# Two modulated transformer layers with indexed and causal attention and feed-forward

A Trainium2 kernel in Tile, and a series of changes to it. Each change is traced through the code, then its result is given.

The kernel runs two transformer layers over 256 tokens, the first with an index-selected top-64 attention mask, the second with a plain causal mask. Weights stream from HBM into `raw` tiles, are split into a high and a low F32R part by ScalarE and VectorE, and are multiplied on TensorE into PSUM tiles of the tags `acc` and `bank`. `Tail` scales each projection, sums squares per token and gets inverse square roots through `rsqrt_cols`; `cross` then adds to the residual, normalises, transposes, and feeds the first two groups of the next projection while the last projection closes. Modulation tiles are multiplied in the background, at a rate set by `pace` and `tick`. The framework generates the semaphores from the recorded reads and writes, and a tile waits for a slot of its tag until an earlier tile's last reader is done.

## The inputs

The reference program's inputs, by name, type and shape:

~~~text
x: float32 [1, 256, 2048]
c: float32 [1, 2048]
positions: int32 [1, 256]
a_w_in: float32 [1, 2048, 4176]
a_w_o: float32 [1, 2048, 2048]
b_w_in: float32 [1, 2048, 6144]
b_w_o: float32 [1, 2048, 2048]
ada_w: float32 [2, 2048, 12288]
ada_b: float32 [2, 12288]
norm_g: float32 [2, 4, 2048]
ffn_w_in: float32 [2, 2048, 11264]
ffn_w_out: float32 [2, 5632, 2048]
~~~

## The kernel

This version passes the check below.

~~~python
from contextlib import ExitStack
import numpy as np
import concourse.bass as bass
import concourse.tile as tile
from concourse import mybir
F32 = mybir.dt.float32
F32R = mybir.dt.float32r
I32 = mybir.dt.int32
AF = mybir.ActivationFunctionType
ALU = mybir.AluOpType
AX = mybir.AxisListType
D = 2048
S = 256
P = 128
KT = D // P
DEPTH = 2
N_HEADS = 16
HD = 128
ROT = 32
KV = 4
IH = 16
ID = 64
IROT = 16
TOPK = 64
DFF = 5632
FT = DFF // P
CUTS = (0, 8, 15, 22)
EPS = 1e-6
APART = 4
THETA = 500000.0
QSCALE = float(HD ** -0.5)
ISCALE = float(IH ** -0.5 * ID ** -0.5)
NEG = -3.0e38
RS = 9.0 / 64.0
GONE = -3.4e38
TWO_PI_HI = 6.28125
TWO_PI_MID = float(np.float32(2 * np.pi - 6.28125).view(np.uint32).__and__(np.uint32(0xFFFFE000)).view(np.float32))
TWO_PI_LO = float(np.float32(2 * np.pi - 6.28125 - TWO_PI_MID))
INV_2PI = float(np.float32(1.0 / (2 * np.pi)))
ROUND_MAGIC = 12582912.0
PI_SAFE = 3.1415925
def trunk(ctx, tc, xT, xn, c, c_cols, pos, consts, mod_b, gains, ada, ada_rows, a_small, a_in, a_o, b_in, b_o, f_in, f_out, out):
    nc = tc.nc
    V, A, T, G = nc.vector, nc.scalar, nc.tensor, nc.gpsimd
    one = ctx.enter_context(tc.tile_pool(name="one", bufs=1))
    blk = ctx.enter_context(tc.tile_pool(name="blk", bufs=20))
    wp = ctx.enter_context(tc.tile_pool(name="wp", bufs=4))
    tmp = ctx.enter_context(tc.tile_pool(name="tmp", bufs=4))
    sm = ctx.enter_context(tc.tile_pool(name="sm", bufs=3))
    psum = ctx.enter_context(tc.tile_pool(name="psum", bufs=5, space=bass.MemoryType.PSUM))
    dram = ctx.enter_context(tc.tile_pool(name="dram", bufs=1, space=bass.MemoryType.DRAM))
    psum_a = ctx.enter_context(tc.tile_pool(name="psum_a", bufs=3, space=bass.MemoryType.PSUM))
    def big(dt=F32, shape=(P, 2, 512)):
        return blk.tile(list(shape), dt, tag="blk", name="blk")
    def t2(shape=(P, 2, 256), dt=F32):
        return tmp.tile(list(shape), dt, tag="t2", name="t2")
    def t1(w=S):
        return tmp.tile([P, w], F32, tag="t1", bufs=8, name="t1")
    def soft(shape):
        return tmp.tile(shape, F32, tag="soft", bufs=3, name="soft")
    def bank():
        return psum_a.tile([P, 512], F32, tag="bank", name="bank")
    def acc():
        return psum.tile([P, 512], F32, tag="acc", name="acc")
    c_b = one.tile([P, D], F32, name="c_b")
    c_row = wp.tile([P, D], F32, tag="ada", bufs=2, name="ada")
    nc.sync.dma_start(c_row[0:1, :], c)
    ones_m = one.tile([P, P], F32, name="ones_m")
    V.memset(ones_m, 1.0 / D)
    x_tile = one.tile([P, KT * S], F32, name="x")
    x = x_tile.rearrange("p (k s) -> p k s", k=KT)
    x_tok = x_tile.rearrange("p (t d) -> p t d", t=2)
    for j in range(0, KT, 4):
        nc.sync.dma_start(x[:, j:j + 4, :], xT[:, j:j + 4, :])
    for i in range(4):
        cb = acc()
        T.matmul(cb, ones_m[0:1, :], c_row[0:1, 512 * i:512 * i + 512], start=True, stop=True)
        A.activation(c_b[:, 512 * i:512 * i + 512], cb, AF.Silu, scale=float(D))
    modraw = one.tile([P, DEPTH * 6 * KT], F32, name="modraw")
    modlate = one.tile([P, 2 * KT], F32, name="modlate")
    def small_inputs():
        modb = one.tile([P, DEPTH * 6 * KT], F32, name="modb")
        nc.sync.dma_start(modb, mod_b)
        gain = one.tile([P, DEPTH * 4 * KT], F32, name="gain")
        nc.sync.dma_start(gain, gains)
        cst = one.tile([P, 4], F32, name="cst")
        nc.sync.dma_start(cst, consts)
        c_col = one.tile([P, KT], F32, name="c_col")
        nc.sync.dma_start(c_col, c_cols)
        A.activation(c_col, c_col, AF.Silu)
        return modb, gain, cst, c_col
    jp = t2((P, P))
    G.iota(jp, pattern=[[1, P]], base=0, channel_multiplier=-1, allow_small_or_imprecise_dtypes=True)
    ident = one.tile([P, P], F32, name="ident")
    V.tensor_scalar(ident, jp, 0.0, None, op0=ALU.is_equal)
    scaled_ident = one.tile([P, P], F32, name="scaled_ident")
    V.tensor_scalar(scaled_ident, ident, RS, None, op0=ALU.mult)
    tri1 = one.tile([P, S], F32, name="tri1")
    V.memset(tri1[:, :P], 0.0)
    tri = tri1[:, P:]
    V.tensor_scalar(tri, jp, 0.0, NEG, op0=ALU.is_gt, op1=ALU.mult)
    def rope_tables(col, cos_t, sin_t):
        posi = tmp.tile([P, S], I32, tag="t2", name="posi")
        nc.sync.dma_start(posi, pos.to_broadcast([P, S]))
        ang = t2((P, S))
        V.tensor_copy(ang, posi)
        V.tensor_scalar(ang, ang, cst[:, col:col + 1], None, op0=ALU.mult)
        n = t2((P, S))
        V.tensor_scalar(n, ang, INV_2PI, ROUND_MAGIC, op0=ALU.mult, op1=ALU.add)
        V.tensor_scalar(n, n, ROUND_MAGIC, None, op0=ALU.subtract)
        for part in (TWO_PI_HI, TWO_PI_MID, TWO_PI_LO):
            V.scalar_tensor_tensor(ang, n, -part, ang, op0=ALU.mult, op1=ALU.add)
        V.tensor_scalar(ang, ang, PI_SAFE, -PI_SAFE, op0=ALU.min, op1=ALU.max)
        A.activation(sin_t, ang, AF.Sin)
        A.activation(n, ang, AF.Sin, scale=0.5)
        V.tensor_mul(n, n, n)
        V.tensor_scalar(cos_t, n, -2.0, 1.0, op0=ALU.mult, op1=ALU.add)
        V.tensor_scalar(sin_t, sin_t, cst[:, col + 1:col + 2], None, op0=ALU.mult)
    def mod_col(layer, part, j):
        i = (layer * 6 + part) * KT + j
        return slice(i, i + 1)
    def ada_tile(layer, part, j):
        w = wp.tile([P, D], F32, tag="ada", bufs=2, name="ada")
        nc.sync.dma_start(w, ada[layer, part * KT + j])
        V.scalar_tensor_tensor(w, w, 1.0, c_b, op0=ALU.mult, op1=ALU.mult,
                               accum_out=modraw[:, mod_col(layer, part, j)])
    def ada_halves(part, j):
        for i, sums in enumerate((modraw, modlate)):
            w = big(F32, (P, D // 2))
            nc.sync.dma_start(w, ada[0, part * KT + j, :, i * (D // 2):(i + 1) * (D // 2)])
            V.scalar_tensor_tensor(w, w, 1.0, c_b[:, i * (D // 2):(i + 1) * (D // 2)], op0=ALU.mult, op1=ALU.mult,
                                   accum_out=sums[:, mod_col(0, part, j)])
    row_bank = []
    def ada_row_tile(layer, part, k):
        w = wp.tile([P, D], F32, tag="ada", bufs=2, name="ada")
        nc.sync.dma_start(w, ada_rows[k])
        if k == 0:
            row_bank.append(acc())
        b = row_bank[-1]
        for q in range(4):
            T.matmul(b[32 * q:32 * q + 32, :], c_col[:, k:k + 1].to_broadcast([P, 32]), w[:, 512 * q:512 * q + 512],
                     start=k == 0, stop=k == KT - 1, tile_position=(0, 32 * q))
        if k < KT - 1:
            return
        rows = t2((P, 512))
        A.activation(rows, b, AF.Copy)
        tb = bank()
        for i in range(4):
            T.transpose(tb[:, i * P:(i + 1) * P], rows[:, i * P:(i + 1) * P], ident)
        i = (layer * 6 + part) * KT
        V.tensor_copy(modraw[:, i:i + KT].rearrange("p (q i) -> p q i", q=4),
                      tb.rearrange("p (i q z) -> p q i z", i=4, q=4)[:, :, :, 0])
    class Pace:
        queue = []
        rate = 0.0
        due = 0.0
        ahead = False
    def ada_steps(n):
        for _ in range(min(n, len(Pace.queue))):
            fn, *args = Pace.queue.pop(0)
            fn(*args)
    def pace(parts, rate):
        assert not Pace.queue, len(Pace.queue)
        Pace.queue = [(ada_tile, layer_, p, j) for layer_, p in parts for j in range(KT)]
        Pace.rate, Pace.due = rate, 0.0
    def tick(dma):
        Pace.due += Pace.rate
        while Pace.due >= 1.0 and Pace.queue:
            Pace.due -= 1.0
            with tc.issue_after(dma.ins):
                ada_steps(1)
    def cols(t, layer, part, per):
        i = (layer * per + part) * KT
        return t[:, i:i + KT]
    def scale_cols(layer, part, norm):
        out = sm.tile([P, KT], F32, tag="cols", name="cols", bufs=8)
        V.tensor_add(out, cols(modraw, layer, part, 6), cols(modb, layer, part, 6))
        V.scalar_tensor_tensor(out, out, 1.0, cols(gain, layer, norm, 4), op0=ALU.add, op1=ALU.mult)
        return out
    def shift_cols(layer, part):
        out = sm.tile([P, KT], F32, tag="cols", name="cols", bufs=8)
        V.tensor_add(out, cols(modraw, layer, part, 6), cols(modb, layer, part, 6))
        return out
    def gate_cols(layer, part, norm):
        out = sm.tile([P, KT], F32, tag="cols", name="cols", bufs=8)
        V.tensor_add(out, cols(modraw, layer, part, 6), cols(modb, layer, part, 6))
        V.tensor_mul(out, out, cols(gain, layer, norm, 4))
        return out
    def row_of(col):
        b = bank()
        T.transpose(b[:KT, :P], col, ident)
        sb = sm.tile([KT, P], F32, tag="row", name="row", bufs=1)
        A.activation(sb, b[:KT, :P], AF.Copy, scale=RS)
        d = dram.tile([1, D], F32, tag="row", name="row_d", bufs=2)
        nc.sync.dma_start(d.rearrange("o (k p) -> (o k) p", p=P), sb)
        halves = [big(F32, (P, D // 2)) for _ in range(2)]
        for i, half in enumerate(halves):
            nc.sync.dma_start(half, d[:, i * (D // 2):(i + 1) * (D // 2)].to_broadcast([P, D // 2]))
        return [halves[g // 2][:, 512 * (g % 2):512 * (g % 2) + 512] for g in range(4)]
    def split(dst_hi, dst_lo, src):
        A.activation(dst_hi, src, AF.Copy)
        V.tensor_sub(dst_lo, src, dst_hi)
    def load_split(src, kk, width, own=False, after=None):
        raw = wp.tile([P, kk, width], F32, tag="raw", bufs=5, name="raw")
        dma = nc.sync.dma_start(raw, src)
        if own:
            hi, lo = (big(F32R, (P, kk, width)) for _ in range(2))
        else:
            hi = wp.tile([P, kk, width], F32R, tag="hi", bufs=4, name="hi")
            lo = wp.tile([P, kk, width], F32R, tag="lo", bufs=4, name="lo")
        if after:
            with tc.issue_after(after[0].ins):
                A.activation(hi, raw, AF.Copy)
            with tc.issue_after(after[1].ins):
                V.tensor_sub(lo, raw, hi)
        elif Pace.ahead:
            with tc.high_priority(offset=100):
                split(hi, lo, raw)
        else:
            split(hi, lo, raw)
        tick(dma)
        return hi, lo
    class Group:
        def __init__(self, srcs, kk, widths, hs, half=False, new=acc, lone=False):
            self.srcs, self.kk, self.widths, self.hs, self.half = srcs, kk, widths, hs, half
            self.lone = lone
            if half and lone:
                self.acc = [new()[:, :S] for _ in widths]
            elif half:
                self.banks = [new() for _ in widths[::2]]
                self.acc = [self.banks[i // 2][:w, (i % 2) * S:(i % 2 + 1) * S] for i, w in enumerate(widths)]
            else:
                self.acc = [new() for _ in widths]
            self.nk = kk * len(srcs)
        def part(self, i, fs, hi, lo):
            def each():
                for f in fs:
                    o = sum(self.widths[:f])
                    for r in range(self.kk):
                        k = i * self.kk + r
                        yield f, self.acc[f], self.widths[f], k, self.hs(k), hi[:, r, o:o + self.widths[f]], lo[:, r, o:o + self.widths[f]]
            def wide(ends):
                for f, a, w, k, h, w_hi, _ in each():
                    if (k == self.nk - 1) == ends:
                        T.matmul(a[:w, :], w_hi, h, start=k == 0, stop=k == self.nk - 1)
            if self.half:
                for f, a, w, k, h, w_hi, w_lo in each():
                    first = k == 0 and (self.lone or f % 2 == 0)
                    T.matmul(a, w_hi, h[:, :S], start=first, stop=False, skip_group_check=True)
                    T.matmul(a, w_hi, h[:, S:], start=False, stop=False, skip_group_check=True)
                for f, a, w, k, h, w_hi, w_lo in each():
                    T.matmul(a, w_lo, h[:, :S], start=False, stop=k == self.nk - 1, skip_group_check=True)
                return
            wide(False)
            for f, a, w, k, h, _, w_lo in each():
                T.matmul(a[:w, S:], w_lo, h[:, :S], start=False, stop=False)
            wide(True)
        def load(self, i, own=False, after=None):
            return load_split(self.srcs[i], self.kk, sum(self.widths), own, after)
        def step(self, i, halves=None):
            hi, lo = halves or self.load(i)
            self.part(i, range(len(self.widths)), hi, lo)
        def run(self, apart=1):
            n = len(self.srcs) - apart
            for i in range(n):
                self.step(i)
            last = [load_split(self.srcs[i], self.kk, sum(self.widths)) for i in range(n, n + apart)]
            for f in range(len(self.widths)):
                for i, (hi, lo) in enumerate(last):
                    self.part(n + i, [f], hi, lo)
            return self
    def evac(dst, g, f, scale=1.0):
        a, w = g.acc[f], g.widths[f]
        if g.half:
            A.activation(dst, a, AF.Copy, scale=scale)
            return
        r = t1()
        A.activation(r[:w], a[:w, S:], AF.Copy, scale=scale)
        if scale == 1.0:
            V.tensor_add(dst, a[:w, :S], r[:w])
        else:
            V.scalar_tensor_tensor(dst, a[:w, :S], scale, r[:w], op0=ALU.mult, op1=ALU.add)
    class TokenGroup:
        def __init__(self, srcs, kk, hs, new=(acc, acc)):
            self.srcs, self.kk, self.hs = srcs, kk, hs
            self.accs = [f() for f in new]
            self.nk = kk * len(srcs)
        def load(self, i, own=False, after=None):
            return load_split(self.srcs[i], self.kk, 512, own, after)
        def part(self, i, ts, hi, lo):
            for t in ts:
                for r in range(self.kk):
                    k = i * self.kk + r
                    h = self.hs(k)
                    for c in (0, S):
                        T.matmul(self.accs[t], h[:, c + t * P:c + (t + 1) * P], hi[:, r, :],
                                 start=k == 0 and c == 0, stop=False)
            for t in ts:
                for r in range(self.kk):
                    k = i * self.kk + r
                    T.matmul(self.accs[t], self.hs(k)[:, t * P:(t + 1) * P], lo[:, r, :],
                             start=False, stop=k == self.nk - 1)
        def step(self, i, halves=None):
            hi, lo = halves or self.load(i)
            self.part(i, range(2), hi, lo)
        def run(self, apart=0, waiting=()):
            n = len(self.srcs) - apart
            for i in range(n):
                self.step(i)
                while i == 1 and waiting:
                    waiting.pop(0)()
            self.left = [(i, *self.load(i)) for i in range(n, len(self.srcs))]
            return self
        def close(self, t):
            for i, hi, lo in self.left:
                self.part(i, [t], hi, lo)
        def out(self):
            v = big()
            for t in range(2):
                A.activation(v[:, t, :], self.accs[t], AF.Copy)
            return v
    def rsqrt_cols(v, n=2):
        y = sm.tile([P, n], F32, tag="ny", name="ny")
        z = sm.tile([P, n], F32, tag="nu", name="nu")
        m = sm.tile([P, n], F32, tag="nm", name="nm")
        V.tensor_scalar(y.bitcast(I32), v.bitcast(I32), -0.5, 1597463007.0, op0=ALU.mult, op1=ALU.add)
        V.tensor_scalar(m, v, RS, None, op0=ALU.mult)
        for w in (v, m):
            for t in range(n):
                c = slice(t, t + 1)
                V.scalar_tensor_tensor(z[:, c], y[:, c], w[:, c], y[:, c], op0=ALU.mult, op1=ALU.mult)
            V.scalar_tensor_tensor(z, z, -10.0 / 3.0, z, op0=ALU.add, op1=ALU.mult)
            V.scalar_tensor_tensor(y, z, 5.0, y, op0=ALU.add, op1=ALU.mult)
        return y
    def by_token(y):
        rb = bank()
        for t in range(2):
            T.matmul(rb[:, t * P:(t + 1) * P], y[:, t:t + 1].to_broadcast([P, P]), scaled_ident, start=True, stop=True)
        r = tmp.tile([P, S], F32, tag="r", bufs=1, name="r")
        A.activation(r, rb[:, :S], AF.Copy)
        return r
    def pick(ps, i):
        return ps.rearrange("p (t c) -> p t c", t=4)[:, 2 * i:2 * i + 2, 0]
    def sum_rows(ps, i, sq, start=True, stop=True):
        for t in range(2):
            T.matmul(ps[:, (2 * i + t) * P:(2 * i + t + 1) * P], sq[:, t * P:(t + 1) * P], ones_m,
                     start=start and t == 0, stop=stop and t == 1, skip_group_check=True)
    def bc(r, n):
        return r[:, None, :].to_broadcast([P, n, S])
    def x_norm():
        ps = bank()
        for j in range(0, KT, 2):
            sq = t2()
            A.activation(sq, x[:, j:j + 2, :], AF.Square)
            V.tensor_add(sq[:, 0, :], sq[:, 0, :], sq[:, 1, :])
            sum_rows(ps, 0, sq[:, 0, :], j == 0, j == KT - 2)
        v = sm.tile([P, 2], F32, tag="x2", bufs=1, name="x2")
        V.tensor_scalar(v, pick(ps, 0), EPS, None, op0=ALU.add)
        return by_token(rsqrt_cols(v)), v
    class Tail:
        def __init__(self, g_c, x2=None):
            self.row, self.x2, self.y = row_of(g_c), x2, None
            self.st = sm.tile([P, 6, 4], F32, tag="st", name="st", bufs=2)
            self.r1, self.r2 = [None] * 2, [None] * 2
        def take(self, g, grp, ts=(0, 1), kept=None):
            if self.y is None:
                self.y = kept or []
            if len(self.y) == g:
                self.y.append(big())
            for t in ts:
                self.one(g, t, grp.accs[t], kept)
            if g == 2:
                n = 2 if self.x2 is None else 6
                self.three = sm.tile([P, 6], F32, tag="three", name="three", bufs=2)
                V.tensor_reduce(self.three[:, :n], self.st[:, :n, 0:3], axis=AX.X, op=ALU.add)
                V.tensor_scalar(self.three[:, 0:2], self.three[:, 0:2], D * EPS, None, op0=ALU.add)
        def one(self, g, t, y, kept):
            out = self.y[g][:, t, :]
            if kept:
                s = t2((P, 512))
                V.tensor_add(s, y, out)
                y = s
            sums = [self.st[:, 2 * i + t, g:g + 1] for i in range(3)]
            A.activation(t2((P, 512)), y, AF.Square, accum_out=sums[0])
            V.tensor_mul(out, y, self.row[g])
            if self.x2 is not None:
                V.scalar_tensor_tensor(t2((P, 512)), out, 1.0, x_tok[:, t, 512 * g:512 * g + 512], op0=ALU.mult,
                                       op1=ALU.mult, accum_out=sums[1])
                A.activation(t2((P, 512)), out, AF.Square, accum_out=sums[2])
        def total(self, i, t, scale):
            v = sm.tile([P, 1], F32, tag="tot%d" % i, name="tot")
            n = 2 * i + t
            V.tensor_scalar(v, self.st[:, n, 3:4], self.three[:, n:n + 1], scale, op0=ALU.add, op1=ALU.mult)
            return v
        def norms(self, t):
            r1 = self.r1[t] = rsqrt_cols(self.total(0, t, 1.0 / D), 1)
            if self.x2 is None:
                return
            xy, gg = self.total(1, t, 2.0 / D), self.total(2, t, 1.0 / D)
            v = sm.tile([P, 1], F32, tag="nv", name="nv")
            V.scalar_tensor_tensor(v, gg, r1, xy, op0=ALU.mult, op1=ALU.add)
            V.scalar_tensor_tensor(v, v, r1, self.x2[:, t:t + 1], op0=ALU.mult, op1=ALU.add)
            V.tensor_scalar(v, v, EPS, None, op0=ALU.max)
            self.r2[t] = rsqrt_cols(v, 1)
        def add_to_x(self, t, f, w):
            xs = x_tok[:, t, f:f + w]
            y = self.y[f // 512][:, t, f % 512:f % 512 + w]
            V.scalar_tensor_tensor(xs, y, self.r1[t], xs, op0=ALU.mult, op1=ALU.add)
            return xs
        def finish(self, grp, kept):
            for t in range(2):
                grp.close(t)
                self.take(3, grp, [t], kept)
                self.norms(t)
                for g in range(4):
                    xs = self.add_to_x(t, 512 * g, 512)
                    nc.sync.dma_start(out[t * P:(t + 1) * P, 512 * g:512 * g + 512], xs)
    def cross(tail, last, kept, a_c, s_c, groups, squares):
        h = []
        gs = groups(lambda k: h[k // 2][:, k % 2, :])
        halves = [g.load(0, own=True) for g in gs]
        a_r = sm.tile([P, KT], F32, tag="cols", name="cols", bufs=8)
        V.tensor_scalar(a_r, a_c, RS, None, op0=ALU.mult)
        scaled = {}
        def unit(jj, t):
            w = 256 if jj < 2 else 512
            if w == 256 or jj % 2 == 0:
                xs = tail.add_to_x(t, 256 * jj, w)
                scaled[t] = t1() if w == 256 else t2((P, 512))
                A.activation(scaled[t], xs, AF.Copy, scale=tail.r2[t])
            b = bank()
            for i in range(2):
                c = P * i + (256 * jj) % w
                T.transpose(b[:, i * P:(i + 1) * P], scaled[t][:, c:c + P], ident)
            if t == 0:
                h.append(big(F32R))
            f = t1().rearrange("p (i s) -> p i s", i=2)
            for i in range(2):
                c = slice(2 * jj + i, 2 * jj + i + 1)
                V.tensor_scalar(f[:, i, :], b[:, i * P:(i + 1) * P], a_r[:, c], s_c[:, c], op0=ALU.mult, op1=ALU.add)
            split(h[jj][:, :, t * P:(t + 1) * P], h[jj][:, :, S + t * P:S + (t + 1) * P], f)
        def parts(jj, t):
            for g, hl in zip(gs, halves):
                g.part(jj, [t], *hl)
        for t in range(2):
            last.close(t)
            tail.take(3, last, [t], kept)
            tail.norms(t)
            unit(0, t)
            parts(0, t)
        for jj in range(1, KT // 2):
            halves = [g.load(jj) for g in gs]
            for t in range(2):
                unit(jj, t)
                parts(jj, t)
        x2 = None
        if squares:
            sx = sm.tile([P, 2, 4], F32, tag="sx", name="sx", bufs=1)
            for t in range(2):
                for g in range(4):
                    A.activation(t2((P, 512)), x_tok[:, t, 512 * g:512 * g + 512], AF.Square, accum_out=sx[:, t, g:g + 1])
            x2 = sm.tile([P, 2], F32, tag="x2", bufs=1, name="x2")
            V.tensor_reduce(x2, sx, axis=AX.X, op=ALU.add)
            V.tensor_scalar(x2, x2, 1.0 / D, EPS, op0=ALU.mult, op1=ALU.add)
        return h, gs, x2
    SWAP16 = [(i + 16) % 32 for i in range(32)]
    SWAP8 = [(i + 8) % 16 if i < 16 else i for i in range(32)]
    def rope_heads(t):
        q, s, u = t1(), t1(), t1()
        for j in range(4):
            A.activation(q[ROT * j:ROT * (j + 1), :], t[0:ROT, j, :], AF.Copy)
        V.stream_shuffle(out=s, in_=q, mask=SWAP16)
        V.tensor_mul(s, s, sin_q)
        V.tensor_mul(u, q, cos_q)
        V.tensor_add(u, u, s)
        for j in range(4):
            A.activation(t[0:ROT, j, :], u[ROT * j:ROT * (j + 1), :], AF.Copy)
    def rope_index(t, m):
        s = t2()[:, :m, :]
        V.stream_shuffle(out=s, in_=t, mask=SWAP8)
        V.tensor_mul(s, s, bc(sin_i, m))
        u = t2()[:, :m, :]
        V.tensor_mul(u, t, bc(cos_i, m))
        V.tensor_add(t, u, s)
    def attend(q, v, heads, o_tiles, mask0, mask1):
        o_tiles += [big(F32R) for _ in range(2)]
        first = bank()
        for n, (qi, kt, vc, h) in enumerate(heads):
            T.matmul(first[:, n * P:(n + 1) * P], q[:, qi, 0:P], kt[:, 0:P], start=True, stop=True)
        second = []
        for half in range(2):
            b = bank()
            for n in range(2):
                qi, kt, vc, h = heads[2 * half + n]
                T.matmul(b[:, n * S:(n + 1) * S], q[:, qi, P:2 * P], kt, start=True, stop=True)
            second.append(b)
        def softmax(ps, m, width, mask):
            p = soft([P, m, width])
            mx = sm.tile([P, m], F32, tag="mx", name="mx")
            rs = sm.tile([P, m], F32, tag="rs", name="rs")
            for i in range(m):
                V.tensor_tensor_reduce(p[:, i, :], ps[:, i * width:(i + 1) * width], mask, 1.0, NEG, ALU.add, ALU.max,
                                       mx[:, i:i + 1])
            V.tensor_scalar(mx, mx, -1.0, None, op0=ALU.mult)
            for i in range(m):
                A.activation(p[:, i, :], p[:, i, :], AF.Exp, bias=mx[:, i:i + 1], accum_out=rs[:, i:i + 1])
            V.reciprocal(rs, rs)
            for i in range(m):
                A.activation(p[:, i, :], p[:, i, :], AF.Copy, scale=rs[:, i:i + 1])
            return p
        p0 = softmax(first, 4, P, mask0)
        for half in range(2):
            p1 = softmax(second[half], 2, S, mask1)
            for n in range(2):
                qi, kt, vc, h = heads[2 * half + n]
                pt = bank()
                T.transpose(pt[:, 0:P], p0[:, 2 * half + n, :], ident)
                T.transpose(pt[:, P:2 * P], p1[:, n, 0:P], ident)
                T.transpose(pt[:, 2 * P:3 * P], p1[:, n, P:2 * P], ident)
                ps = tmp.tile([P, 3 * P], F32, tag="pT", bufs=2, name="pT")
                A.activation(ps, pt[:, :3 * P], AF.Copy)
                o = bank()
                T.matmul(o[:, 0:S], v[:, 0, vc], ps[:, 0:S], start=True, stop=False)
                T.matmul(o[:, P:S], v[:, 1, vc], ps[:, S:S + P], start=False, stop=True)
                dst = o_tiles[h // 2]
                split(dst[:, h % 2, :S], dst[:, h % 2, S:], o[:, :S])
    def ffn_groups(layer, which):
        return lambda hs: [TokenGroup([f_in[layer, n, i] for i in range(KT // 2)], 2, hs) for n in which]
    def activate(grp, act):
        uts = []
        for t in range(2):
            gt, ut = t1(), t1()
            A.activation(gt, grp.accs[t][:, 256:], AF.Silu)
            V.tensor_mul(ut, grp.accs[t][:, :256], gt)
            uts.append(ut)
        def turn():
            b = bank()
            for t in range(2):
                for i in range(2):
                    T.transpose(b[:, i * S + t * P:i * S + (t + 1) * P], uts[t][:, i * P:(i + 1) * P], ident)
            split(act[:, :, :S], act[:, :, S:], b.rearrange("p (i s) -> p i s", i=2))
        return turn
    def ffn(layer, h, first, tail):
        hs = lambda k: h[k // 2][:, k % 2, :]
        ready = list(first)
        parts = list(zip(CUTS, CUTS[1:]))
        kept = []
        for n, (start, end) in enumerate(parts):
            acts, waiting = [], []
            for i in range(start, end):
                grp = ready.pop(0) if ready else ffn_groups(layer, [i])(hs)[0].run(waiting=waiting)
                acts.append(big(F32R))
                waiting.append(activate(grp, acts[-1]))
            ends = n == len(parts) - 1
            if ends:
                tail = tail()
            for g in range(4):
                grp = TokenGroup([f_out[layer, g, i] for i in range(start, end)], 2,
                                 lambda k: acts[k // 2][:, k % 2, :]).run(APART if ends and g == 3 else 0, waiting)
                if ends and g < 3:
                    tail.take(g, grp, kept=kept)
                elif not ends:
                    if n == 0:
                        kept.append(big())
                    for t in range(2):
                        if n == 0:
                            A.activation(kept[g][:, t, :], grp.accs[t], AF.Copy)
                        else:
                            V.tensor_add(kept[g][:, t, :], grp.accs[t], kept[g][:, t, :])
        return tail, grp, kept
    def ada_in(jj):
        for j in (2 * jj, 2 * jj + 1):
            for p in (1, 0):
                ada_halves(p, j)
    ada_in(0)
    modb, gain, cst, c_col = small_inputs()
    r, x2 = x_norm()
    cos_q = one.tile([P, S], F32, name="cos_q")
    sin_q = one.tile([P, S], F32, name="sin_q")
    h = []
    hs = lambda k: h[k // 2][:, k % 2, :]
    grp_i = [Group([a_in[n, i] for i in range(8)], 2, [P] * 4, hs, half=True) for n in range(2)]
    grp_k = Group([a_in[2, i] for i in range(8)], 2, [P] * 4, hs, half=True, new=bank)
    grp_v = TokenGroup([a_in[3, i] for i in range(8)], 2, hs, (acc, bank))
    qi_t = [big(F32, (P, 4, S)) for _ in range(2)]
    for jj in range(KT // 2):
        if jj == 2:
            rope_tables(0, cos_q, sin_q)
        if jj == 5:
            index = big(F32, (P, 4, S))
            cos_i, sin_i = index[:, 0, :], index[:, 1, :]
            rope_tables(2, cos_i, sin_i)
        if jj < KT // 2 - 1:
            ada_in(jj + 1)
        j = 2 * jj
        a_c = sm.tile([P, 2], F32, tag="ac", name="ac")
        s_c = sm.tile([P, 2], F32, tag="sc", name="sc")
        cs = slice(KT + j, KT + j + 2)
        V.tensor_add(a_c, modraw[:, cs], modb[:, cs])
        V.tensor_add(s_c, modraw[:, j:j + 2], modb[:, j:j + 2])
        V.tensor_add(a_c, a_c, modlate[:, cs])
        V.tensor_add(s_c, s_c, modlate[:, j:j + 2])
        V.scalar_tensor_tensor(a_c, a_c, 1.0, gain[:, j:j + 2], op0=ALU.add, op1=ALU.mult)
        ht = big(F32R)
        f = t2()
        V.tensor_mul(f, x[:, j:j + 2, :], bc(r, 2))
        for i in range(2):
            A.activation(f[:, i, :], f[:, i, :], AF.Identity, scale=a_c[:, i:i + 1], bias=s_c[:, i:i + 1])
        split(ht[:, :, :S], ht[:, :, S:], f)
        h.append(ht)
        for g in grp_i:
            g.step(jj)
        grp_k.step(jj)
        grp_v.step(jj)
    for i in range(4):
        evac(qi_t[0][:, i, :], grp_i[0], i)
    grp_s = Group([a_small[i] for i in range(2)], 8, [ID + IH], hs, half=True)
    for i in range(2):
        grp_s.step(i)
    Pace.ahead = True
    pace([(0, 4), (0, 3)], 0.75)
    rows = [(ada_row_tile, 0, 2, k) for k in range(KT)]
    Pace.queue = [t for i in range(4) for t in Pace.queue[2 * i:2 * i + 2] + rows[4 * i:4 * i + 4]] + Pace.queue[8:]
    Pace.due = 5.0
    ada_steps(3)
    ki_t = t2()[:, 0:1, :]
    sw = t1()
    evac(sw[0:ID + IH], grp_s, 0)
    nc.sync.dma_start(ki_t[0:ID, 0, :], sw[0:ID])
    nc.sync.dma_start(ki_t[ID:2 * ID, 0, :], sw[0:ID])
    rope_index(ki_t, 1)
    wi_ps = bank()
    for t in range(2):
        T.transpose(wi_ps[:, t * IH:(t + 1) * IH], sw[ID:ID + IH, t * P:(t + 1) * P], ident[ID:ID + IH, ID:ID + IH])
    wi = sm.tile([P, 2 * IH], F32, tag="wi", bufs=1, name="wi")
    A.activation(wi, wi_ps[:, :2 * IH], AF.Copy, scale=ISCALE)
    for n in range(2):
        for i in range(4):
            if n:
                evac(qi_t[n][:, i, :], grp_i[n], i)
        for i in (0, 2):
            rope_index(qi_t[n][:, i:i + 2, :], 2)
    k_t = big(F32, (P, 4, S))
    for i in range(4):
        evac(k_t[:, i, :], grp_k, i)
    v_t = grp_v.out()
    masks = []
    for t in range(2):
        width = (t + 1) * P
        isc = index[:, 2 + t, :width]
        for quad in range(IH // 4):
            for i in range(2):
                b = bank()
                for n in range(2):
                    pair = 2 * quad + n
                    T.matmul(b[:, n * width:(n + 1) * width],
                             qi_t[pair // 4][i * ID:(i + 1) * ID, pair % 4, t * P:(t + 1) * P],
                             ki_t[i * ID:(i + 1) * ID, 0, :width], start=True, stop=True)
                rl = t2((P, 2, width))
                A.activation(rl, b[:, :2 * width].rearrange("p (m w) -> p m w", m=2), AF.Relu)
                for n in range(2):
                    col = t * IH + 2 * (2 * quad + n) + i
                    if quad == 0 and i == 0 and n == 0:
                        V.tensor_scalar(isc, rl[:, 0, :], wi[:, col:col + 1], None, op0=ALU.mult)
                    else:
                        V.scalar_tensor_tensor(isc, rl[:, n, :], wi[:, col:col + 1], isc, op0=ALU.mult, op1=ALU.add)
        V.tensor_add(isc[:, t * P:], isc[:, t * P:], tri)
        for _ in range(TOPK // 8):
            m8 = sm.tile([P, 8], F32, tag="m8", name="m8")
            V.max(out=m8, in_=isc)
            V.match_replace(out=isc, in_to_replace=m8, in_values=isc, imm_value=GONE)
        V.tensor_scalar(isc, isc, -3.35e38, NEG, op0=ALU.is_gt, op1=ALU.mult)
        V.tensor_tensor(isc[:, t * P:], isc[:, t * P:], tri, op=ALU.min)
        masks.append(isc)
    for t in range(2):
        nc.sync.dma_start(x_tok[:, t, :], xn[t * P:(t + 1) * P, :])
    rope_heads(k_t)
    o_t = []
    for hg in range(4):
        q_t = big(F32, (P, 4, S))
        g = Group([a_in[4 + hg, i] for i in range(8)], 2, [P] * 4, hs, half=True).run()
        for i in range(4):
            evac(q_t[:, i, :], g, i, QSCALE)
        rope_heads(q_t)
        attend(q_t, v_t,
               [(i, k_t[:, hg, :], slice(hg * HD, (hg + 1) * HD), 4 * hg + i) for i in range(4)],
               o_t, *masks)
    def out_proj(w, o_t, tail):
        for g in range(4):
            grp = TokenGroup([w[g, i] for i in range(8)], 2, lambda k: o_t[k // 2][:, k % 2, :]).run(APART if g == 3 else 0)
            if g < 3:
                tail.take(g, grp)
        return tail, grp, None
    Pace.ahead = False
    Pace.rate = 0.5
    end = out_proj(a_o, o_t, Tail(gate_cols(0, 2, 1), x2))
    h, first, x2 = cross(*end, scale_cols(0, 4, 2), shift_cols(0, 3), ffn_groups(0, (0, 1)), True)
    pace([(0, 5), (1, 1), (1, 0), (1, 2)], 0.36)
    end = ffn(0, h, first, lambda: Tail(gate_cols(0, 5, 3), x2))
    def b_group(n, hs, new=acc):
        return Group([b_in[n, i] for i in range(8)], 2, [P] * 4, hs, new=new)
    def v_groups(which):
        return lambda hs: [TokenGroup([b_in[8 + n, i] for i in range(8)], 2, hs) for n in which]
    h, first, x2 = cross(*end, scale_cols(1, 1, 0), shift_cols(1, 0), v_groups((0, 1)), True)
    hs = lambda k: h[k // 2][:, k % 2, :]
    pace([(1, 4), (1, 3)], 0.5)
    o_t = []
    v_ready = [g.out() for g in first]
    for hg in range(4):
        k_t = big(F32, (P, 4, S))
        q_t = big(F32, (P, 4, S))
        g = b_group(4 + hg, hs).run()
        for i in range(4):
            evac(k_t[:, i, :], g, i)
        rope_heads(k_t)
        g = b_group(hg, hs).run()
        for i in range(4):
            evac(q_t[:, i, :], g, i, QSCALE)
        rope_heads(q_t)
        v_t = v_ready.pop(0) if v_ready else v_groups([hg])(hs)[0].run().out()
        attend(q_t, v_t,
               [(i, k_t[:, i, :], slice(i * HD, (i + 1) * HD), 4 * hg + i) for i in range(4)],
               o_t, tri, tri1)
    end = out_proj(b_o, o_t, Tail(gate_cols(1, 2, 1), x2))
    h, first, _ = cross(*end, scale_cols(1, 4, 2), shift_cols(1, 3), ffn_groups(1, (0, 1)), False)
    pace([(1, 5)], 0.12)
    tail, last, kept = ffn(1, h, first, lambda: Tail(gate_cols(1, 5, 3)))
    tail.finish(last, kept)
def _chunks(w, kk=2):
    k, n = w.shape
    return np.ascontiguousarray(w.reshape(k // (P * kk), kk, P, n // 512, 512).transpose(3, 0, 2, 1, 4))
def _columns(v):
    return np.ascontiguousarray(v.reshape(-1, P).T)
def _constants():
    out = np.zeros((P, 4), np.float32)
    def fill(col, base, half):
        f = np.float32(THETA) ** (-np.arange(half, dtype=np.float32) / np.float32(half))
        out[base:base + half, col] = f
        out[base + half:base + 2 * half, col] = f
        out[base:base + half, col + 1] = -1.0
        out[base + half:base + 2 * half, col + 1] = 1.0
    for n in range(P // ROT):
        fill(0, ROT * n, ROT // 2)
    fill(2, 0, IROT // 2)
    fill(2, ID, IROT // 2)
    return out
def kernel(x, c, positions, a_w_in, a_w_o, b_w_in, b_w_o, ada_w, ada_b, norm_g, ffn_w_in, ffn_w_out):
    import concourse.bacc as bacc
    from concourse.bass_utils import run_bass_kernel_spmd
    x, c, positions, a_w_in, a_w_o, b_w_in, b_w_o, ada_w, ada_b, norm_g, ffn_w_in, ffn_w_out = (
        np.asarray(v) for v in
        (x, c, positions, a_w_in, a_w_o, b_w_in, b_w_o, ada_w, ada_b, norm_g, ffn_w_in, ffn_w_out))
    aw = a_w_in[0]
    n_q, n_kv, n_qi = N_HEADS * HD, KV * HD, IH * ID
    q0, k0, v0, i0 = 0, n_q, n_q + n_kv, n_q + 2 * n_kv
    ki0 = i0 + n_qi
    a_in = _chunks(np.concatenate([aw[:, i0:ki0], aw[:, k0:v0], aw[:, v0:i0], aw[:, q0:k0]], axis=1))
    a_small = np.ascontiguousarray(aw[:, ki0:ki0 + ID + IH].reshape(2, 8, P, ID + IH).transpose(0, 2, 1, 3))
    f_in = []
    for l in range(DEPTH):
        u = ffn_w_in[l][:, :DFF].reshape(D, DFF // 256, 1, 256)
        g = ffn_w_in[l][:, DFF:].reshape(D, DFF // 256, 1, 256)
        f_in.append(_chunks(np.concatenate([u, g], axis=2).reshape(D, 2 * DFF)))
    f_out = [_chunks(ffn_w_out[l]) for l in range(DEPTH)]
    arrays = {
        "xT": np.ascontiguousarray(x[0].T.reshape(KT, P, S).transpose(1, 0, 2)),
        "xn": np.ascontiguousarray(x[0]),
        "c": np.ascontiguousarray(c),
        "c_cols": _columns(c),
        "pos": np.ascontiguousarray(positions),
        "consts": _constants(),
        "mod_b": _columns(ada_b),
        "gains": _columns(norm_g),
        "ada": np.ascontiguousarray(ada_w.transpose(0, 2, 1)).reshape(DEPTH, 6 * KT, P, D),
        "ada_rows": np.ascontiguousarray(ada_w[0].reshape(KT, P, 6, D)[:, :, 2, :]),
        "a_small": a_small,
        "a_in": a_in,
        "a_o": _chunks(a_w_o[0]),
        "b_in": _chunks(b_w_in[0]),
        "b_o": _chunks(b_w_o[0]),
        "f_in": np.stack(f_in),
        "f_out": np.stack(f_out),
    }
    nc = bacc.Bacc("TRN2", target_bir_lowering=False, num_devices=1)
    args = [nc.dram_tensor(n, a.shape, mybir.dt.from_np(a.dtype), kind="ExternalInput").ap() for n, a in arrays.items()]
    out = nc.dram_tensor("out", (S, D), F32, kind="ExternalOutput").ap()
    with tile.TileContext(nc) as tc, ExitStack() as ctx:
        trunk(ctx, tc, *args, out)
    r = run_bass_kernel_spmd(nc, [arrays], core_ids=[0])
    return np.asarray(r.results[0]["out"])[None]
~~~

## The check

Each version is built for the chip and then run in the instruction-level simulator with its race detector on. The run must end, and the outputs must be finite and agree with the reference within bounds. A version can fail by a data race (a PSUM bank conflict among them), a semaphore race, a deadlock, NaN or inf, wrong values, a read of memory that it has not written, or a refusal by the build. The simulator fills memory that was never written with NaN and refuses most reads of bytes that still belong to an earlier tile. Tile gives a tile its slot at its first write; tiles of one tag take their slots in the order in which the code first writes them, while other ready work may be reordered; a deadlock over slots is found when the kernel is built.

## Change 1, to the kernel above

~~~diff
--- before.py
+++ after.py
@@ -27,6 +27,7 @@
 CUTS = (0, 8, 15, 22)
 EPS = 1e-6
 APART = 4
+WARM = 10
 THETA = 500000.0
 QSCALE = float(HD ** -0.5)
 ISCALE = float(IH ** -0.5 * ID ** -0.5)
@@ -198,13 +199,15 @@
             nc.sync.dma_start(half, d[:, i * (D // 2):(i + 1) * (D // 2)].to_broadcast([P, D // 2]))
         return [halves[g // 2][:, 512 * (g % 2):512 * (g % 2) + 512] for g in range(4)]
     def split(dst_hi, dst_lo, src):
-        A.activation(dst_hi, src, AF.Copy)
-        V.tensor_sub(dst_lo, src, dst_hi)
-    def load_split(src, kk, width, own=False, after=None):
+        return A.activation(dst_hi, src, AF.Copy), V.tensor_sub(dst_lo, src, dst_hi)
+    def load_split(src, kk, width, own=None, after=None):
         raw = wp.tile([P, kk, width], F32, tag="raw", bufs=5, name="raw")
         dma = nc.sync.dma_start(raw, src)
-        if own:
+        if own == "blk":
             hi, lo = (big(F32R, (P, kk, width)) for _ in range(2))
+        elif own == "ada":
+            both = wp.tile([P, 2, kk, width], F32R, tag="ada", bufs=2, name="ada")
+            hi, lo = both[:, 0], both[:, 1]
         else:
             hi = wp.tile([P, kk, width], F32R, tag="hi", bufs=4, name="hi")
             lo = wp.tile([P, kk, width], F32R, tag="lo", bufs=4, name="lo")
@@ -218,7 +221,8 @@
                 split(hi, lo, raw)
         else:
             split(hi, lo, raw)
-        tick(dma)
+        if not own and not after:
+            tick(dma)
         return hi, lo
     class Group:
         def __init__(self, srcs, kk, widths, hs, half=False, new=acc, lone=False):
@@ -255,7 +259,7 @@
             for f, a, w, k, h, _, w_lo in each():
                 T.matmul(a[:w, S:], w_lo, h[:, :S], start=False, stop=False)
             wide(True)
-        def load(self, i, own=False, after=None):
+        def load(self, i, own=None, after=None):
             return load_split(self.srcs[i], self.kk, sum(self.widths), own, after)
         def step(self, i, halves=None):
             hi, lo = halves or self.load(i)
@@ -285,7 +289,7 @@
             self.srcs, self.kk, self.hs = srcs, kk, hs
             self.accs = [f() for f in new]
             self.nk = kk * len(srcs)
-        def load(self, i, own=False, after=None):
+        def load(self, i, own=None, after=None):
             return load_split(self.srcs[i], self.kk, 512, own, after)
         def part(self, i, ts, hi, lo):
             for t in ts:
@@ -314,13 +318,17 @@
         def close(self, t):
             for i, hi, lo in self.left:
                 self.part(i, [t], hi, lo)
+        def warm(self, other, n):
+            i, hi, _ = self.left[-1]
+            for r in range(n):
+                T.matmul(other.accs[0], self.hs(i * self.kk)[:, :P], hi[:, 0, :], start=True, stop=True)
         def out(self):
             v = big()
             for t in range(2):
                 A.activation(v[:, t, :], self.accs[t], AF.Copy)
             return v
     def rsqrt_cols(v, n=2):
-        y = sm.tile([P, n], F32, tag="ny", name="ny")
+        y = sm.tile([P, n], F32, tag="ny", name="ny", bufs=5)
         z = sm.tile([P, n], F32, tag="nu", name="nu")
         m = sm.tile([P, n], F32, tag="nm", name="nm")
         V.tensor_scalar(y.bitcast(I32), v.bitcast(I32), -0.5, 1597463007.0, op0=ALU.mult, op1=ALU.add)
@@ -330,8 +338,8 @@
                 c = slice(t, t + 1)
                 V.scalar_tensor_tensor(z[:, c], y[:, c], w[:, c], y[:, c], op0=ALU.mult, op1=ALU.mult)
             V.scalar_tensor_tensor(z, z, -10.0 / 3.0, z, op0=ALU.add, op1=ALU.mult)
-            V.scalar_tensor_tensor(y, z, 5.0, y, op0=ALU.add, op1=ALU.mult)
-        return y
+            end = V.scalar_tensor_tensor(y, z, 5.0, y, op0=ALU.add, op1=ALU.mult)
+        return y, end
     def by_token(y):
         rb = bank()
         for t in range(2):
@@ -356,7 +364,7 @@
             sum_rows(ps, 0, sq[:, 0, :], j == 0, j == KT - 2)
         v = sm.tile([P, 2], F32, tag="x2", bufs=1, name="x2")
         V.tensor_scalar(v, pick(ps, 0), EPS, None, op0=ALU.add)
-        return by_token(rsqrt_cols(v)), v
+        return by_token(rsqrt_cols(v)[0]), v
     class Tail:
         def __init__(self, g_c, x2=None):
             self.row, self.x2, self.y = row_of(g_c), x2, None
@@ -393,15 +401,17 @@
             V.tensor_scalar(v, self.st[:, n, 3:4], self.three[:, n:n + 1], scale, op0=ALU.add, op1=ALU.mult)
             return v
         def norms(self, t):
-            r1 = self.r1[t] = rsqrt_cols(self.total(0, t, 1.0 / D), 1)
+            r1, end = rsqrt_cols(self.total(0, t, 1.0 / D), 1)
+            self.r1[t] = r1
             if self.x2 is None:
-                return
+                return end
             xy, gg = self.total(1, t, 2.0 / D), self.total(2, t, 1.0 / D)
             v = sm.tile([P, 1], F32, tag="nv", name="nv")
             V.scalar_tensor_tensor(v, gg, r1, xy, op0=ALU.mult, op1=ALU.add)
             V.scalar_tensor_tensor(v, v, r1, self.x2[:, t:t + 1], op0=ALU.mult, op1=ALU.add)
             V.tensor_scalar(v, v, EPS, None, op0=ALU.max)
-            self.r2[t] = rsqrt_cols(v, 1)
+            self.r2[t], end = rsqrt_cols(v, 1)
+            return end
         def add_to_x(self, t, f, w):
             xs = x_tok[:, t, f:f + w]
             y = self.y[f // 512][:, t, f % 512:f % 512 + w]
~~~

This change makes `own` a string in `load_split`, skips `tick` for some loads, gives `ny` five slots, adds `warm`, and makes `rsqrt_cols` return its last instruction too. Two things are to be checked: whether the `own=True` loads in `cross` get tiles that can be released in time beside those in `last.left`, and whether every caller of `rsqrt_cols` takes the column tile from the returned pair.

`cross` still passes `own=True`. In `load_split`, `True` equals neither `"blk"` nor `"ada"`, so both loads take the `else` branch and need two `hi` and two `lo` tiles. Each tag has `bufs=4`, and `last.left` holds four of each, since `APART = 4`. Those are last read by `last.close(1)`, which the code writes after `parts(0, 0)`, the first reader of the new pairs. `close(1)` reads only `left` and `self.hs`, adds to `last.accs[1]`, whose slot dates from the earlier steps, and uses nothing from `unit` or `parts`. It is ready work that can go ahead of `parts(0, 0)`, so the slots come free and the two splits run.

`rsqrt_cols` now ends in `return y, end` and has three call sites. `x_norm` hands `rsqrt_cols(v)[0]` to `by_token`. `norms` unpacks `r1, end`, stores `r1` in `self.r1[t]`, and later unpacks into `self.r2[t], end`. Every operand is the column tile. The four such tiles of one `Tail` fit the five `ny` slots.

Verdict: it passes the check.

Result: the version passed the check.

## Change 2, on top of change 1

~~~diff
--- before.py
+++ after.py
@@ -328,7 +328,7 @@
                 A.activation(v[:, t, :], self.accs[t], AF.Copy)
             return v
     def rsqrt_cols(v, n=2):
-        y = sm.tile([P, n], F32, tag="ny", name="ny", bufs=5)
+        y = sm.tile([P, n], F32, tag="ny", name="ny")
         z = sm.tile([P, n], F32, tag="nu", name="nu")
         m = sm.tile([P, n], F32, tag="nm", name="nm")
         V.tensor_scalar(y.bitcast(I32), v.bitcast(I32), -0.5, 1597463007.0, op0=ALU.mult, op1=ALU.add)
@@ -418,17 +418,33 @@
             V.scalar_tensor_tensor(xs, y, self.r1[t], xs, op0=ALU.mult, op1=ALU.add)
             return xs
         def finish(self, grp, kept):
+            n = 2
+            grp.close(0)
+            self.take(3, grp, [0], kept)
+            end = self.norms(0)
+            grp.close(1)
+            sums = [acc() for _ in range(n)]
+            for g in range(n):
+                T.matmul(sums[g], ident, x_tok[:, 1, 512 * g:512 * g + 512], start=True, stop=False)
+            with tc.issue_after(end.ins):
+                self.take(3, grp, [1], kept)
+                self.norms(1)
             for t in range(2):
-                grp.close(t)
-                self.take(3, grp, [t], kept)
-                self.norms(t)
+                if t:
+                    diag = t1()[:, :P]
+                    V.tensor_scalar(diag, ident, self.r1[1], None, op0=ALU.mult)
                 for g in range(4):
-                    xs = self.add_to_x(t, 512 * g, 512)
+                    xs = x_tok[:, t, 512 * g:512 * g + 512]
+                    if t and g < n:
+                        T.matmul(sums[g], diag, self.y[g][:, t, :], start=False, stop=True)
+                        A.activation(xs, sums[g], AF.Copy)
+                    else:
+                        self.add_to_x(t, 512 * g, 512)
                     nc.sync.dma_start(out[t * P:(t + 1) * P, 512 * g:512 * g + 512], xs)
     def cross(tail, last, kept, a_c, s_c, groups, squares):
         h = []
         gs = groups(lambda k: h[k // 2][:, k % 2, :])
-        halves = [g.load(0, own=True) for g in gs]
+        halves = [[g.load(jj, own=own) for g in gs] for jj, own in enumerate(("ada", "blk"))]
         a_r = sm.tile([P, KT], F32, tag="cols", name="cols", bufs=8)
         V.tensor_scalar(a_r, a_c, RS, None, op0=ALU.mult)
         scaled = {}
@@ -445,23 +461,36 @@
             if t == 0:
                 h.append(big(F32R))
             f = t1().rearrange("p (i s) -> p i s", i=2)
-            for i in range(2):
-                c = slice(2 * jj + i, 2 * jj + i + 1)
-                V.tensor_scalar(f[:, i, :], b[:, i * P:(i + 1) * P], a_r[:, c], s_c[:, c], op0=ALU.mult, op1=ALU.add)
-            split(h[jj][:, :, t * P:(t + 1) * P], h[jj][:, :, S + t * P:S + (t + 1) * P], f)
+            c, d = (slice(2 * jj + i, 2 * jj + i + 1) for i in range(2))
+            V.tensor_scalar(f[:, 0, :], b[:, :P], a_r[:, c], s_c[:, c], op0=ALU.mult, op1=ALU.add)
+            A.activation(f[:, 1, :], b[:, P:2 * P], AF.Identity, scale=a_r[:, d], bias=s_c[:, d])
+            return split(h[jj][:, :, t * P:(t + 1) * P], h[jj][:, :, S + t * P:S + (t + 1) * P], f)
         def parts(jj, t):
-            for g, hl in zip(gs, halves):
+            for g, hl in zip(gs, halves[jj]):
                 g.part(jj, [t], *hl)
-        for t in range(2):
-            last.close(t)
-            tail.take(3, last, [t], kept)
-            tail.norms(t)
-            unit(0, t)
-            parts(0, t)
-        for jj in range(1, KT // 2):
-            halves = [g.load(jj) for g in gs]
+        last.close(0)
+        tail.take(3, last, [0], kept)
+        end = tail.norms(0)
+        unit(0, 0)
+        last.close(1)
+        last.warm(gs[0], WARM)
+        with tc.issue_after(end.ins):
+            tail.take(3, last, [1], kept)
+        unit(1, 0)
+        parts(0, 0)
+        parts(1, 0)
+        end = tail.norms(1)
+        after = unit(0, 1)
+        with tc.issue_after(end.ins):
+            unit(1, 1)
+        parts(0, 1)
+        parts(1, 1)
+        for jj in range(2, KT // 2):
+            halves.append([g.load(jj, after=after if jj == 2 else None) for g in gs])
+            with tc.issue_after(end.ins):
+                for t in range(2):
+                    unit(jj, t)
             for t in range(2):
-                unit(jj, t)
                 parts(jj, t)
         x2 = None
         if squares:
~~~

This change returns `ny` to the pool's default slots, reorders `cross` with early loads, `warm` and `issue_after`, and forms part of `finish` on TensorE. Two things are to be checked: whether each `ny` tile in `cross` can get a slot given the edges from `end.ins`, and whether the `warm` matmuls into `gs[0].accs[0]` leave nothing in the sums that `parts` builds there.

`norms` makes two `ny` tiles per token half, and pool `sm` has `bufs=3`. `r1[0]`, `r2[0]` and `r1[1]` take all three slots, so `r2[1]` waits at its first write, `V.tensor_scalar(y.bitcast(I32), ...)`. The first two are read up to `unit(6, 0)`, the third up to `unit(6, 1)`. From `jj` = 2 every `unit` stands under `with tc.issue_after(end.ins)`, and `end` is the last write of `r2[1]`. The VectorE `add_to_x` that would release `r1[0]` is therefore behind `end`; the ScalarE scaling that would release `r2[0]` needs that `add_to_x`; `end` needs a slot. The circle is closed.

Loads stop too. The `jj` = 2 splits are issued after `after`, from `unit(0, 1)`, which needs `r2[1]`, and later `hi` tiles keep their order behind them. Two `raw` tiles for `jj` = 2, two for 3 and one for 4 fill `bufs=5`, and the next load waits.

`warm` does no harm: `parts(0, 0)` opens `gs[0].accs[0]` with `start=True` and overwrites all 512 columns.

Verdict: it deadlocks.

Result: the version deadlocked.

~~~text
DeadlockException: Deadlock detected!
Tile raw_4309 (needed by I-4310, InstDMACopy from kernel.py::205) is waiting for a slot of tag 'raw' (without tag= or offset=, a tile's tag is its name) of pool 'wp' (bufs=5); all of that tag's slots are held by raw_4191, raw_4197, raw_4250, raw_4256, raw_4303.
Tile ny_4134 (needed by I-4137, InstTensorScalarPtr from kernel.py::334) is waiting for a slot of tag 'ny' (without tag= or offset=, a tile's tag is its name) of pool 'sm' (bufs=3); all of that tag's slots are held by ny_3994, ny_4013, ny_4115.
If the tiles on a line above must be live at the same time, raise bufs= for their tag or give some of them another tag.
  line 826, in kernel: with tile.TileContext(nc) as tc, ExitStack() as ctx:
~~~

## Change 3, on top of change 1

~~~diff
--- before.py
+++ after.py
@@ -418,12 +418,28 @@
             V.scalar_tensor_tensor(xs, y, self.r1[t], xs, op0=ALU.mult, op1=ALU.add)
             return xs
         def finish(self, grp, kept):
+            n = 2
+            grp.close(0)
+            self.take(3, grp, [0], kept)
+            end = self.norms(0)
+            grp.close(1)
+            sums = [acc() for _ in range(n)]
+            for g in range(n):
+                T.matmul(sums[g], ident, x_tok[:, 1, 512 * g:512 * g + 512], start=True, stop=False)
+            with tc.issue_after(end.ins):
+                self.take(3, grp, [1], kept)
+                self.norms(1)
             for t in range(2):
-                grp.close(t)
-                self.take(3, grp, [t], kept)
-                self.norms(t)
+                if t:
+                    diag = t1()[:, :P]
+                    V.tensor_scalar(diag, ident, self.r1[1], None, op0=ALU.mult)
                 for g in range(4):
-                    xs = self.add_to_x(t, 512 * g, 512)
+                    xs = x_tok[:, t, 512 * g:512 * g + 512]
+                    if t and g < n:
+                        T.matmul(sums[g], diag, self.y[g][:, t, :], start=False, stop=True)
+                        A.activation(xs, sums[g], AF.Copy)
+                    else:
+                        self.add_to_x(t, 512 * g, 512)
                     nc.sync.dma_start(out[t * P:(t + 1) * P, 512 * g:512 * g + 512], xs)
     def cross(tail, last, kept, a_c, s_c, groups, squares):
         h = []
~~~

This change rewrites `finish` so that two column blocks of the second token half are summed in PSUM by matmuls with `ident` and `diag`, with some work queued behind `end`. Two things are to be checked: whether the `sums` tiles fit in the `acc` slots and hold exactly x plus the scaled y, and whether `norms` returns an instruction behind which the second half can be issued.

Tag `acc` has five slots. In `finish` the last group holds two, and `sums` adds `n = 2`, so four are in use. Each `sums[g]` is `[P, 512]` in F32, 2 KiB, one bank of its own. The matmul with `ident` has `start=True` and writes x to all 512 columns. The Trainium skill's page on PSUM says that a later matmul without that flag adds where the bit is set, so the one with `diag` adds. `diag` is `ident` times the column `self.r1[1]`, hence row p receives `r1[1][p]` times `self.y[g][p, 1, :]`, the same sum that `add_to_x` forms. The ScalarE copy into `xs` follows both matmuls, as it reads their result.

This `Tail` is built without `x2`, so `norms(0)` leaves by `return end`, where `end` is the last write of `r1[0]`. That instruction needs only `close(0)`, the first `take` and work written before them. The block behind `end.ins` holds the second `take` and `norms(1)`, on which `end` does not depend, so the edge makes no circle.

Verdict: it passes the check.

Result: the version passed the check.

## Change 4, on top of change 3

~~~diff
--- before.py
+++ after.py
@@ -27,7 +27,6 @@
 CUTS = (0, 8, 15, 22)
 EPS = 1e-6
 APART = 4
-WARM = 10
 THETA = 500000.0
 QSCALE = float(HD ** -0.5)
 ISCALE = float(IH ** -0.5 * ID ** -0.5)
@@ -199,15 +198,13 @@
             nc.sync.dma_start(half, d[:, i * (D // 2):(i + 1) * (D // 2)].to_broadcast([P, D // 2]))
         return [halves[g // 2][:, 512 * (g % 2):512 * (g % 2) + 512] for g in range(4)]
     def split(dst_hi, dst_lo, src):
-        return A.activation(dst_hi, src, AF.Copy), V.tensor_sub(dst_lo, src, dst_hi)
-    def load_split(src, kk, width, own=None, after=None):
+        A.activation(dst_hi, src, AF.Copy)
+        V.tensor_sub(dst_lo, src, dst_hi)
+    def load_split(src, kk, width, own=False, after=None):
         raw = wp.tile([P, kk, width], F32, tag="raw", bufs=5, name="raw")
         dma = nc.sync.dma_start(raw, src)
-        if own == "blk":
+        if own:
             hi, lo = (big(F32R, (P, kk, width)) for _ in range(2))
-        elif own == "ada":
-            both = wp.tile([P, 2, kk, width], F32R, tag="ada", bufs=2, name="ada")
-            hi, lo = both[:, 0], both[:, 1]
         else:
             hi = wp.tile([P, kk, width], F32R, tag="hi", bufs=4, name="hi")
             lo = wp.tile([P, kk, width], F32R, tag="lo", bufs=4, name="lo")
@@ -221,8 +218,7 @@
                 split(hi, lo, raw)
         else:
             split(hi, lo, raw)
-        if not own and not after:
-            tick(dma)
+        tick(dma)
         return hi, lo
     class Group:
         def __init__(self, srcs, kk, widths, hs, half=False, new=acc, lone=False):
@@ -328,7 +324,7 @@
                 A.activation(v[:, t, :], self.accs[t], AF.Copy)
             return v
     def rsqrt_cols(v, n=2):
-        y = sm.tile([P, n], F32, tag="ny", name="ny", bufs=5)
+        y = sm.tile([P, n], F32, tag="ny", name="ny")
         z = sm.tile([P, n], F32, tag="nu", name="nu")
         m = sm.tile([P, n], F32, tag="nm", name="nm")
         V.tensor_scalar(y.bitcast(I32), v.bitcast(I32), -0.5, 1597463007.0, op0=ALU.mult, op1=ALU.add)
~~~

This change removes `WARM`, makes `own` a boolean that selects `blk` tiles, restores the unconditional `tick` and the value-less `split`, and returns `ny` to the default slots. Two things are to be checked: whether three `ny` slots serve the `r1` and `r2` tiles of both token halves in `cross`, and whether every remaining use of `own`, `split` and `WARM` agrees with the restored definitions.

`r1[0]`, `r2[0]`, `r1[1]` and `r2[1]` are four `ny` tiles for three slots, so `r2[1]` needs one back. `r1[0]` is read in `norms(0)` and by five calls of `add_to_x` for half 0: widths 256, 256, 512, 512, 512. Each is one VectorE instruction that reads `y`, `r1[0]` and `x_tok` and writes `x_tok`; none first-writes a tile. Their inputs are complete after `take(3, last, [0], kept)` and `norms(0)`. This `cross` has no `issue_after`, so all five are ready work that can run before `norms(1)` ends. The slot of `r1[0]` then goes to `r2[1]`. `finish`, without `x2`, makes only two such tiles.

`own=True` in `cross` is truthy and selects `big`, while the `None` defaults of both `load` methods are falsy and select `hi` and `lo`. Every call of `split` stands as a statement, so nothing uses its value, and no caller of `load` passes `after`. `warm` takes its count as `n`, so no line reads `WARM`. `rsqrt_cols` still returns the pair that its callers unpack or index.

Verdict: it passes the check.

Result: the version passed the check.

## Change 5, on top of change 3

~~~diff
--- before.py
+++ after.py
@@ -259,7 +259,7 @@
             for f, a, w, k, h, _, w_lo in each():
                 T.matmul(a[:w, S:], w_lo, h[:, :S], start=False, stop=False)
             wide(True)
-        def load(self, i, own=None, after=None):
+        def load(self, i, own=False, after=None):
             return load_split(self.srcs[i], self.kk, sum(self.widths), own, after)
         def step(self, i, halves=None):
             hi, lo = halves or self.load(i)
@@ -444,7 +444,7 @@
     def cross(tail, last, kept, a_c, s_c, groups, squares):
         h = []
         gs = groups(lambda k: h[k // 2][:, k % 2, :])
-        halves = [g.load(0, own=True) for g in gs]
+        halves = [[g.load(jj, own=own) for g in gs] for jj, own in enumerate(("ada", "blk"))]
         a_r = sm.tile([P, KT], F32, tag="cols", name="cols", bufs=8)
         V.tensor_scalar(a_r, a_c, RS, None, op0=ALU.mult)
         scaled = {}
@@ -461,23 +461,36 @@
             if t == 0:
                 h.append(big(F32R))
             f = t1().rearrange("p (i s) -> p i s", i=2)
-            for i in range(2):
-                c = slice(2 * jj + i, 2 * jj + i + 1)
-                V.tensor_scalar(f[:, i, :], b[:, i * P:(i + 1) * P], a_r[:, c], s_c[:, c], op0=ALU.mult, op1=ALU.add)
-            split(h[jj][:, :, t * P:(t + 1) * P], h[jj][:, :, S + t * P:S + (t + 1) * P], f)
+            c, d = (slice(2 * jj + i, 2 * jj + i + 1) for i in range(2))
+            V.tensor_scalar(f[:, 0, :], b[:, :P], a_r[:, c], s_c[:, c], op0=ALU.mult, op1=ALU.add)
+            A.activation(f[:, 1, :], b[:, P:2 * P], AF.Identity, scale=a_r[:, d], bias=s_c[:, d])
+            return split(h[jj][:, :, t * P:(t + 1) * P], h[jj][:, :, S + t * P:S + (t + 1) * P], f)
         def parts(jj, t):
-            for g, hl in zip(gs, halves):
+            for g, hl in zip(gs, halves[jj]):
                 g.part(jj, [t], *hl)
-        for t in range(2):
-            last.close(t)
-            tail.take(3, last, [t], kept)
-            tail.norms(t)
-            unit(0, t)
-            parts(0, t)
-        for jj in range(1, KT // 2):
-            halves = [g.load(jj) for g in gs]
+        last.close(0)
+        tail.take(3, last, [0], kept)
+        end = tail.norms(0)
+        unit(0, 0)
+        last.close(1)
+        last.warm(gs[0], WARM)
+        with tc.issue_after(end.ins):
+            tail.take(3, last, [1], kept)
+        unit(1, 0)
+        parts(0, 0)
+        parts(1, 0)
+        end = tail.norms(1)
+        after = unit(0, 1)
+        with tc.issue_after(end.ins):
+            unit(1, 1)
+        parts(0, 1)
+        parts(1, 1)
+        for jj in range(2, KT // 2):
+            halves.append([g.load(jj, after=after if jj == 2 else None) for g in gs])
+            with tc.issue_after(end.ins):
+                for t in range(2):
+                    unit(jj, t)
             for t in range(2):
-                unit(jj, t)
                 parts(jj, t)
         x2 = None
         if squares:
~~~

This change reorders `cross` with two early sets of loads, `warm` and `issue_after`, moves half of each modulation to ScalarE, and sets the default of `own` in `Group.load` to `False`. Two things are to be checked: whether the `ny` tiles live in `cross` fit their slots given the edges from `end.ins`, and whether the `ada` and `blk` tiles loaded early can all get slots.

Tag `ny` has `bufs=5`. One `cross` keeps `r1[0]`, `r2[0]`, `r1[1]` and `r2[1]`, four tiles, until `unit(6, 0)` and `unit(6, 1)`. The `unit` calls from `jj` = 2 are queued behind `end`, the last write of `r2[1]`. That write needs `close(1)`, the second `take` and a slot, and the slot exists without releasing any of the other three. Tiles of an earlier `Tail` are released by earlier `unit` calls, which have no edge to this `end`. Each `issue_after` thus points back to an instruction that waits on nothing in its block.

With two groups, `"ada"` makes two tiles for two slots. Earlier `ada` tiles are read by work written before `cross`, and `load_split` skips `tick` for these loads. `"blk"` makes four tiles: with two row halves, four of `y` and eight of `o_t` that is 18, and `h[0]` and `h[1]` make 20 of 20. `last.close(1)` and `warm` need no `h` tile, and after them all eight of `o_t` are free for the other six. After `ffn`, seven `acts` replace `o_t`, one fewer. `False` as the default selects `hi` and `lo`, as `None` does.

Verdict: it passes the check.

Result: the version passed the check.
